# A change to a kernel

A Trainium2 kernel in raw Bass. Each change is traced through the code before it is run; then its result is given, and at the end why.

## The inputs

From the reference program:

~~~python
D_MODEL = 1024
BATCH = 1
SEQ = 256
DEPTH = 2
CHUNK = 64
Q_BLOCK = 128
NORM_EPS = 1e-6
DA_HEADS = 4
DA_HEAD_DIM = 64
DA_V_DIM = 2 * DA_HEAD_DIM
DA_WIDTH = DA_HEADS * DA_V_DIM
ROT_DIM = DA_HEAD_DIM // 4
ROPE_THETA = 500000.0
SSM_GROUP = 16
SSM_GROUPS = 16
SSM_WIDTH = SSM_GROUP * SSM_GROUPS
SSM_STATE = 64
RW_HEADS = 4
RW_HEAD_DIM = 64
RW_WIDTH = RW_HEADS * RW_HEAD_DIM
RW_DECAY_RANK = 32
RW_AAA_RANK = 32
RW_GATE_RANK = 64
RW_LN_EPS = 64e-5
MIX_WIDTH = DA_WIDTH + SSM_WIDTH + RW_WIDTH
DA_COLS = 3 * DA_WIDTH
RW_COLS = 3 * RW_WIDTH + RW_DECAY_RANK + RW_AAA_RANK + RW_GATE_RANK
IN_COLS = DA_COLS + SSM_WIDTH + RW_COLS
PEER_HEADS = 8
N_KEYS = 128
N_EXPERTS = N_KEYS * N_KEYS
PEER_KEY_DIM = 128
PEER_TOPK = 16
PEER_TOKEN_BLOCK = 128
kernel_name = 'hybrid_diffattn_s5_rwkv7_peer'
~~~

The reference program's inputs, by name, type and shape:

~~~text
x: float32 [1, 256, 1024]
positions: int32 [1, 256]
norm_mix: float32 [2, 1024]
w_in: float32 [2, 1024, 2688]
da_q_norm: float32 [2, 4, 2, 64]
da_k_norm: float32 [2, 4, 2, 64]
da_lambda: float32 [2, 4, 64]
da_subln: float32 [2, 128]
ssm_lambda_re: float32 [2, 16, 64]
ssm_lambda_im: float32 [2, 16, 64]
ssm_b_re: float32 [2, 16, 64, 16]
ssm_b_im: float32 [2, 16, 64, 16]
ssm_c_re: float32 [2, 16, 16, 64]
ssm_c_im: float32 [2, 16, 16, 64]
ssm_d: float32 [2, 16, 16]
ssm_log_dt: float32 [2, 16]
ssm_w_glu: float32 [2, 256, 256]
ssm_b_glu: float32 [2, 256]
ssm_out_norm: float32 [2, 256]
rw_mu: float32 [2, 896]
rw_decay_up: float32 [2, 32, 256]
rw_decay_w0: float32 [2, 256]
rw_aaa_up: float32 [2, 32, 256]
rw_aaa_a0: float32 [2, 256]
rw_gate_up: float32 [2, 64, 256]
rw_k_k: float32 [2, 256]
rw_k_a: float32 [2, 256]
rw_r_k: float32 [2, 4, 64]
rw_ln_w: float32 [2, 256]
rw_ln_b: float32 [2, 256]
w_out: float32 [2, 1024, 1024]
norm_ffn: float32 [2, 1024]
peer_w_q: float32 [2, 1024, 2048]
peer_sub_keys: float32 [2, 8, 2, 128, 128]
peer_u: float32 [2, 16384, 1024]
peer_v: float32 [2, 16384, 1024]
~~~

## The kernel

This version passes the check below. Parts that the changes do not touch are left out, as marked.

~~~python
import math
from contextlib import ExitStack
import numpy as np
import concourse.bass as bass
from concourse import mybir
F32 = mybir.dt.float32
I32 = mybir.dt.int32
U32 = mybir.dt.uint32
ALU = mybir.AluOpType
ACT = mybir.ActivationFunctionType
AX = mybir.AxisListType
P = 128
D_MODEL = 1024
# ... lines 14 to 17 left out
KD = D_MODEL // P
# ... lines 19 to 21 left out
HEADS = 4
HD = 64
# ... lines 24 to 130 left out
LEVELS = 7
NL = LEVELS - 1
# ... lines 133 to 155 left out
        self.sem, self.engine, self.count = sem, engine, 0
# ... lines 157 to 162 left out
def build_program(nc, A, out):
    ctx = ExitStack()
    with ctx:
        def sb(name, shape, dt=F32):
            return ctx.enter_context(nc.sbuf_tensor(name, shape, dt))
        def sem(name):
            return ctx.enter_context(nc.semaphore(name))
# ... lines 170 to 199 left out
        kT = sb("kT", [P, HEADS, SEQ])
        qT = sb("qT", [P, HEADS, P])
# ... lines 202 to 204 left out
        level = sb("level", [P, LEVELS, P])
# ... lines 206 to 208 left out
        ident = sb("ident", [P, P])
# ... lines 210 to 214 left out
        state = sb("state", [P, 2, HD])
        state0 = sb("state0", [P, 2, HD])
# ... lines 217 to 247 left out
        lam_raw4 = lam_raw.rearrange("p (a m d) -> p a m d", m=2, d=HD)
        b_t = rows[3].rearrange("p (a b c) -> p a b c", a=4, b=16)
        ti, pi, xi = (work[:, P * i:P * i + P].bitcast(I32) for i in range(3))
        mask_i = rows[6][:, 0:LEVELS * P].bitcast(I32).rearrange("p (a b) -> p a b", b=P)
        def scratch(at, shape):
            size = int(np.prod(shape))
# ... lines 254 to 259 left out
        mT, nT, rbT, rkT = (scratch(512 * i, [HEADS, P]) for i in range(4))
        inv, invT, prod = (scratch(2048 + 512 * i, [HEADS, P]) for i in range(3))
        ms = [scratch(3584 + 512 * i, [HEADS, P]) for i in range(2)]
# ... lines 263 to 267 left out
        rhs = scratch(4608, [HEADS, HD])
        sa = scratch(4864, [HEADS, HD])
# ... lines 270 to 276 left out
        bank_all = ctx.enter_context(nc.psum_tensor("bank", [P, 8, 512], F32))
        bank = [bank_all[:, i, :] for i in range(8)]
        def quad(i):
            return bank[i][:, :].rearrange("p (a t) -> p a t", t=P)
# ... lines 281 to 292 left out
            return (0, 1) if n else (4, 3)
        def v_bank(n):
            return 3 if n else 5
        def mask_banks(n):
# ... lines 297 to 302 stand in the diff
            r0, k = ROW[name]
            c = r0 + layer * k + i
            return pcol[:, c:c + 1]
        s_setup, s_small, s_b, s_late = (sem(i) for i in ("vectors_loaded", "small_loaded", "b_loaded", "late_loaded"))
# ... lines 307 to 320 left out
        halo, raw_ok, cc_ok = sem("halo"), sem("raw_ok"), sem("cc_ok")
        qk_sq, qk_ss, qk_sd, qk_ok = sem("qk_sq"), sem("qk_ss"), sem("qk_sd"), sem("qk_ok")
        v_ok, qkT_ps, qT_ok, kT_ok = sem("v_ok"), sem("qkT_ps"), sem("qT_ok"), sem("kT_ok")
# ... lines 324 to 330 stand in the diff
        gelu_ok, glu_ps, glu_th, glu_sq, gss_ps, gss_sd, mix_s = (sem(i) for i in ("gelu_ok", "glu_ps", "glu_th", "glu_sq", "gss_ps", "gss_sd", "mix_s"))
        sc_ps, max_ok, exp_ok, comb_ok, aT_ps, aT_ok = (sem(i) for i in ("sc_ps", "max_ok", "exp_ok", "comb_ok", "aT_ps", "aT_ok"))
        o_sq_ok, oss_ps, oss_sd, mix_d = (sem(i) for i in ("o_sq_ok", "oss_ps", "oss_sd", "mix_d"))
# ... lines 334 to 373 left out
        def probs_view(n):
            return wring[:, RING_AT[n, "probs"] % WRING, :].rearrange("p (m a k) -> p m a k", m=2, a=HEADS)
# ... lines 376 to 383 left out
        def _(sp):
            def load(n, name):
# ... lines 386 to 396 left out
                if name == "keys":
                    dst, src = slot.rearrange("p (a d) -> p a d", d=P), A["peer_sub_keys"][layer].rearrange("h m k d -> k (h m) d")
                elif name in OUT_NAMES:
                    k = OUT_K[name]
                    dst = slot.rearrange("p (k c) -> p k c", c=D_MODEL)
                    src = A["w_out"][layer].rearrange("(k p) n -> p k n", p=P)[:, k:k + 2, :]
                elif name == NARROW[n > 0]:
                    dst = slot[:, 0:KD * P].rearrange("p (k c) -> p k c", c=P)
                    src = A["w_in"][layer].rearrange("(k p) n -> p k n", p=P)[:, :, DA_COLS + 1024:DA_COLS + 1152]
                elif name in DA_NAMES:
                    half_, c0 = int(name[2]) % 2, DA_COL[n][f"da{int(name[2]) // 2 * 2}"]
                    k = 4 * half_
                    dst = slot.rearrange("p (k c) -> p k c", c=512)
                    src = A["w_in"][layer].rearrange("(k p) n -> p k n", p=P)[:, k:k + 4, c0:c0 + 512]
                elif n:
# ... lines 412 to 414 left out
                    dst = slot.rearrange("p (k c) -> p k c", c=512)
                    src = table.rearrange("(k p) n -> p k n", p=P)[:, k:k + 4, c0:c0 + 512]
                else:
                    table, c0 = (A["peer_w_q"][layer], 256 * int(name[1])) if name in Q_NAMES else (A["w_in"][layer], DA_COLS + 256 * int(name[2]))
                    dst = slot.rearrange("p (k c) -> p k c", c=256)
                    src = table.rearrange("(k p) n -> p k n", p=P)[:, :, c0:c0 + 256]
                sp.dma_start(dst, src).then_inc(loaded, 16)
# ... lines 422 to 431 left out
            for n, name in RPLAN[1:]:
# ... lines 433 to 446 left out
                if name == (DA_NAMES[4] if n == 0 else BC_NAMES[0]) and n % TILES == 0:
# ... lines 448 to 455 left out
                    for j, gain in enumerate(("da_q_norm", "da_k_norm")):
                        src = A[gain][layer].rearrange("h m d -> (h m d)").unsqueeze(0)
                        sp.dma_start(gain_qk[:, j, :], src.broadcast_to([P, 512])).then_inc(s_gain, 16)
                    sp.dma_start(gain_ffn[:, :], A["norm_ffn"][layer:layer + 1, :].broadcast_to([P, D_MODEL])).then_inc(s_gain, 16)
# ... lines 460 to 466 left out
        def _(pool):
# ... lines 468 to 489 left out
            pool.dma_start(lam_raw[:, :], A["da_lambda"].rearrange("l a b -> (l a b)").unsqueeze(0).broadcast_to([P, 512])).then_inc(s_lam, 16)
# ... lines 491 to 506 left out
        def _(act):
            own = Chain(s_act, act)
            A_ = nc.scalar.activation
            act.dma_start(dt_row[:, :], A["ssm_log_dt"].rearrange("l g -> (l g)").unsqueeze(0).broadcast_to([P, DEPTH * GROUPS])).then_inc(s_small, 16)
# ... lines 511 to 514 left out
            def setup_step():
# ... lines 516 to 520 left out
                A_(small[:, 0:1], eps[:, 0:1], ACT.Copy).then_inc(st_step, 1)
                act.wait_ge(st_step, 1)
            def setup_trig():
# ... lines 524 to 528 left out
                A_(small[:, 0:1], eps[:, 0:1], ACT.Copy).then_inc(st_trig, 1)
                act.wait_ge(st_trig, 1)
            def input_map():
                act.wait_ge(st_bps, 1)
                own.add(A_(bT[:, 0:2, :, :].rearrange("p a b c -> p (a b) c"), quad(6), ACT.Copy))
                A_(bT[:, 2:4, :, :].rearrange("p a b c -> p (a b) c"), quad(7), ACT.Copy).then_inc(st_input, 1)
                act.wait_ge(s_act, own.count)
                act.wait_ge(st_input, 1)
            def output_map():
                act.wait_ge(st_fill, 1)
                act.wait_ge(st_cps, 1)
                for a in range(2 * DEPTH):
                    layer, hb_ = a // 2, a % 2
                    for ri in range(2):
                        src = quad(a // 2)[:, 2 * (a % 2) + ri, :].rearrange("p (b q c) -> p b q c", q=2, c=GCH)
                        for q in range(2):
                            ps_ = slice(64 * q, 64 * q + 64)
                            own.add(A_(cT[ps_, layer, 4 * hb_:4 * hb_ + 4, ri, 16 * q:16 * q + 16], src[ps_, :, q, :], ACT.Copy,
                                       scale=-1.0 if ri else 1.0))
                act.wait_ge(s_act, own.count)
                A_(small_a[:, 31:32], eps[:, 0:1], ACT.Copy).then_inc(st_done, 1)
                act.wait_ge(st_done, 1)
            def mixing(n, layer, t):
# ... lines 552 to 555 left out
                def decays():
# ... lines 557 to 566 left out
                    A_(small_m[:, 8:9], eps[:, 0:1], ACT.Copy).then_inc(exps, 1)
# ... lines 568 to 577 left out
                def lora():
# ... lines 579 to 585 left out
                    A_(rw["g"][:, :, :], quad(3)[:, 0:2, :], ACT.Copy).then_inc(lora_ok, 1)
# ... lines 587 to 591 left out
                def qk_lengths():
                    act.wait_ge(qk_ss, n + 1)
                    A_(small_m[:, 32:48], small_m[:, 16:32], ACT.Sqrt, bias=eps[:, 0:1], scale=1.0 / HD).then_inc(qk_sd, 1)
                    act.wait_ge(qk_sd, n + 1)
                def turned_q():
                    act.wait_ge(qkT_ps, 2 * n + 1)
                    A_(qT[:, :, :], quad(qkb[0]), ACT.Copy).then_inc(qT_ok, 1)
# ... lines 599 to 612 left out
                def softmax(hp):
                    act.wait_ge(max_ok, 2 * n + hp + 1)
                    if hp == 0:
                        chunk_used(act, *RPLAN[RING_AT[n, "probs"] - WRING])
                    for m in range(2):
                        for j in range(2):
                            i = 4 * hp + 2 * m + j
                            ins = A_(probs[:, m, 2 * hp + j, 0:kv], score_banks(n, (hp,), m)[:, j, :], ACT.Exp, bias=small_a[:, 8 + i:9 + i],
                                     scale=SCALE, accum_out=small_a[:, 16 + i:17 + i])
                            if m + j < 2:
                                own.add(ins)
                    act.wait_ge(s_act, own.count)
                    ins.then_inc(exp_ok, 1)
                    act.wait_ge(exp_ok, 2 * n + hp + 1)
                def turned_probs(hp):
                    act.wait_ge(aT_ps, 2 * n + hp + 1 if n else 2)
                    aT = probs[:, 1, 2 * hp:2 * hp + 2, 0:kv].rearrange("p a (c t) -> p c a t", t=P)
                    A_(aT, bank[5][:, 0 if n else 256 * hp:2 * kv if n else 256 * hp + 256].rearrange("p (c a t) -> p c a t", a=2, t=P),
                       ACT.Copy).then_inc(aT_ok, 1)
                    act.wait_ge(aT_ok, 2 * n + hp + 1)
                def values():
                    chunk_used(act, n, "da1" if n else "da5")
                    A_(v_tok[:, t, :], bank[v_bank(n)][:, :], ACT.Copy).then_inc(v_ok, 1)
# ... lines 636 to 647 left out
                def turned_h():
                    act.wait_ge(hT_ps, 2 * n + 1)
                    for k in range(4):
                        ins = A_(h_cm[:, k, :], quad(0)[:, k, :], ACT.Copy, scale=col("norm_mix", layer, k))
# ... lines 652 to 656 left out
                def s5_fields():
                    act.wait_ge(raw_ok, 3 * n + 1)
                    for b in range(4):
                        rs = slice(32 * b, 32 * b + 32)
                        ins = A_(u4[rs, b, :, :], raw[rs, 0:2, 1:P + 1], ACT.Copy)
# ... lines 662 to 665 left out
                def lora_inputs():
                    act.wait_ge(cc_ok, n + 1)
                    own(A_(rw_lora[0:32, :], cc[0:32, 6, :], ACT.Tanh))
                    own(A_(rw_lora[32:64, :], cc[32:64, 6, :], ACT.Copy))
                    A_(rw_lora[64:128, :], cc[64:128, 6, :], ACT.Tanh, scale=0.5).then_inc(lora_a, 1)
                    act.wait_ge(lora_a, n + 1)
                def product(k):
# ... lines 673 to 678 stand in the diff
                    own.add(A_(tok[:, 0:2, :, :].rearrange("p a b t -> p (a b) t"), quad(tb), ACT.Copy))
                    act.wait_ge(s_act, own.count)
                    A_(tok[:, 2, :, :], quad(tb + 1)[:, 0:2, :], ACT.Copy).then_inc(tok_ok, 1)
                    act.wait_ge(tok_ok, n + 1)
                def solved():
                    act.wait_ge(sa_ps, n + 1)
                    A_(sa[:, :, :], bank[2][:, 0:256].rearrange("p (a t) -> p a t", t=HD), ACT.Copy).then_inc(sa_ok, 1)
                    act.wait_ge(sa_ok, n + 1)
                def deviation():
                    act.wait_ge(var_ps, n + 1)
                    A_(rw["ep"][:, :, :], quad(1)[:, 0:2, :], ACT.Sqrt, bias=eps[:, 1:2], scale=1.0 / HD).then_inc(var_sd, 1)
                    act.wait_ge(var_sd, n + 1)
                def first():
# ... lines 692 to 700 left out
                    A_(raw[:, 0:4, 1:P + 1], quad(2), ACT.Copy).then_inc(raw_ok, 1)
                    s5_fields()
                    chunk_used(act, 0, "bc3")
                    A_(raw[:, 4:8, 1:P + 1], quad(3), ACT.Copy).then_inc(raw_ok, 1)
                    chunk_used(act, 0, "bc4")
                    A_(raw[:, 8:9, 1:P + 1], quad(4)[:, 0:1, :], ACT.Copy).then_inc(raw_ok, 1)
# ... lines 707 to 712 left out
                    decays()
                    output_map()
                    squares()
                    input_map()
# ... lines 717 to 732 stand in the diff
                    solved()
                    s5_gelu()
                    s5_tanh()
                    s5_root()
# ... lines 737 to 749 left out
                A_(raw[:, 0:4, 1:P + 1], bank_all[:, 2:6, 0:P], ACT.Copy).then_inc(raw_ok, 1)
# ... lines 751 to 753 left out
                A_(raw[:, 8:9, 1:P + 1], quad(0)[:, 0:1, :], ACT.Copy).then_inc(raw_ok, 1)
                yield "da0"
                chunk_used(act, n, "bc4")
                A_(raw[:, 4:8, 1:P + 1], bank_all[:, 2:6, 0:P], ACT.Copy).then_inc(raw_ok, 1)
# ... lines 758 to 761 left out
                yield "da5"
# ... lines 763 to 774 left out
                yield "abkr"
                s5_root()
                for k in range(1, LEVELS):
                    yield f"c{k}"
# ... lines 779 to 784 stand in the diff
                        turned_probs(0)
                        softmax(1)
                    if k == 6:
                        turned_probs(1)
# ... lines 789 to 795 left out
            def normed_copied(n):
                act.wait_ge(f_h, n + 1)
                for i in range(2):
                    A_(hb_psum[n][:, i, :], normed[:, n % 2, 512 * i:512 * i + 512], ACT.Copy).then_inc(hb_ok, 1)
            def peer(n, layer, t):
                yield "fT"
                act.wait_ge(fT_ps, 2 * n + 1)
                A_(hb_cm[:, 0:4, :], quad(2), ACT.Copy).then_inc(fT_a, 1)
                act.wait_ge(fT_a, n + 1)
                def key_columns(i):
# ... lines 806 to 809 left out
                    A_(keys_cm[:, 4 * i:4 * i + 4, :], quad((0, 1, 4, 5)[i]), ACT.Copy).then_inc(key_ok, 1)
# ... lines 811 to 822 left out
                for g, heads in enumerate(TOP):
# ... lines 824 to 826 left out
                    A_(q_cm[:, 2 * heads[0]:2 * heads[-1] + 2, :], bank_all[:, b0:b0 + 2 * len(heads), 0:P] if n else quad(g % 2)[:, 0:2 * len(heads), :],
                       ACT.Copy).then_inc(pq_ok, 1)
# ... lines 829 to 832 left out
                    A_(scores[:, 2 * heads[0]:2 * heads[-1] + 2, :], score_bank(n, g)[:, 0:2 * len(heads), :], ACT.Copy,
# ... lines 834 to 850 left out
            def gather(n, q0, q1):
                for q in range(q0, q1):
                    r = q + AHEAD
                    if r < ROWS and not ON_DVE[r]:
# ... lines 855 to 858 left out
                        A_(diag[:, p % DIAGS, :], ident[:, :], ACT.Copy, scale=weight[:, slot:slot + 1]).then_inc(s_diag, 1)
# ... lines 860 to 883 left out
        def _(dve):
# ... lines 885 to 888 left out
            tt(ident[:], ti[:], pi[:], ALU.is_equal).then_inc(st_masks, 1)
# ... lines 890 to 900 left out
            def more_masks():
                levels(range(5, LEVELS))
                own(ts(head_ones[:], mask_i[:, 6, :], 0.0, None, ALU.is_equal))
                own(tt(lower0[:], lower0[:], level[:, 0, :], ALU.mult))
            def strict_levels():
                own(tt(level[:, :, :], level[:, :, :], strict[:, :].unsqueeze(1).broadcast_to([P, LEVELS, P]), ALU.mult))
# ... lines 907 to 954 left out
            def setup_input():
# ... lines 956 to 968 left out
                for ri, op in ((0, ALU.subtract), (1, ALU.add)):
                    for q in range(2):
                        ps_ = slice(64 * q, 64 * q + 64)
                        dst = bd[ps_, :, ri, :].rearrange("p a (b c) -> p a b c", c=32)[:, :, :, 16 * q:16 * q + 16]
# ... lines 973 to 975 left out
                V.tensor_copy(small_p[:, 0:1], ident[:, 0:1]).then_inc(st_bd, 1)
# ... lines 977 to 1000 left out
            def mixing(n, layer, t):
# ... lines 1002 to 1008 left out
                def s5_turn(hf):
                    dve.wait_ge(bu_ps, 2 * n + hf + 1)
                    bs = slice(4 * hf, 4 * hf + 4)
                    ec, es = (e[:, 4 * hf:4 * hf + 4, :] for e in (e_cos, e_sin))
                    re_, im_ = s5_in(n, hf)
                    tt(zin[0][:, bs, :], re_, ec, ALU.mult)
                    tt(z[0][:, bs, :], im_, es, ALU.mult)
                    tt(zin[1][:, bs, :], im_, ec, ALU.mult)
                    own.add(tt(z[1][:, bs, :], re_, es, ALU.mult))
                    dve.wait_ge(s_dve, own.count)
                    own.add(tt(zin[0][:, bs, :], zin[0][:, bs, :], z[0][:, bs, :], ALU.add))
                    dve.wait_ge(s_dve, own.count)
                    tt(zin[1][:, bs, :], zin[1][:, bs, :], z[1][:, bs, :], ALU.subtract).then_inc(z_ok, 1)
                    dve.wait_ge(z_ok, 2 * n + hf + 1)
# ... lines 1023 to 1185 left out
                def qk_sums():
                    dve.wait_ge(qk_sq, n + 1)
                    V.tensor_reduce(small_m[:, 16:32], sqs[:, :, :].rearrange("p a (b d) -> p (a b) d", d=HD), AX.X, ALU.add).then_inc(qk_ss, 1)
                    dve.wait_ge(qk_ss, n + 1)
                def qk_normed():
                    dve.wait_ge(qk_sd, n + 1)
                    own(V.reciprocal(small_m[:, 32:48], small_m[:, 32:48]))
                    for i in range(2):
                        r8 = small_m[:, 32 + 8 * i:40 + 8 * i].unsqueeze(2).broadcast_to([P, 8, HD])
                        own.add(tt(qk[:, i, :].rearrange("p (b d) -> p b d", d=HD), bank[qkb[i]][:, :].rearrange("p (b d) -> p b d", d=HD), r8, ALU.mult))
# ... lines 1196 to 1198 left out
                    r = qk[:, :, :].rearrange("p a (b d) -> p (a b) d", d=HD)
                    r1, r2 = r[:, :, 0:ROT], r[:, :, ROT:2 * ROT]
                    c8, s8 = (a[:, 16 + ROT * t:16 + ROT * t + ROT].unsqueeze(1).broadcast_to([P, 16, ROT]) for a in (cs, sn))
# ... lines 1202 to 1210 left out
                def masked_by(dst, par, src, mask):
                    own.add(tt(dst[:, 2 * par:2 * par + 2, :], src, mask.unsqueeze(1).broadcast_to([P, 2, P]), ALU.mult))
                def inverse_begun():
                    dve.wait_ge(mats, n + 1)
                    for par in range(2):
                        masked_by(mT, par, quad(par)[:, 0:2, :], strict[:, :])
                        masked_by(inv, par, quad(par)[:, 2:4, :], lower0[:, :])
                    dve.wait_ge(s_dve, own.count)
                    ib = ident[:, :].unsqueeze(1).broadcast_to([P, HEADS, P])
                    tt(inv[:, :, :], inv[:, :, :], ib, ALU.add)
                    own(tt(invT[:, :, :], mT[:, :, :], level[:, 0:1, :].broadcast_to([P, HEADS, P]), ALU.mult))
                    tt(invT[:, :, :], invT[:, :, :], ib, ALU.add).then_inc(masked, 1)
                    dve.wait_ge(masked, n + 1)
                    next_level(1)
                def rest_masked():
                    nb, kb = mask_banks(n)
                    dve.wait_ge(mats_out, n + 1)
                    for par in range(2):
                        masked_by(rkT, par, quad(kb[par])[:, 0:2, :], incl[:, :])
                        masked_by(nT, par, quad(nb[par])[:, 0:2, :], strict[:, :])
                        masked_by(rbT, par, quad(nb[par])[:, 2:4, :], incl[:, :])
                    dve.wait_ge(s_dve, own.count)
# ... lines 1233 to 1250 stand in the diff
                    ins.then_inc(rhs_ok, 1)
                    dve.wait_ge(rhs_ok, n + 1)
                def outputs():
                    dve.wait_ge(y_ps, n + 1)
                    for par in range(2):
                        ps_ = slice(64 * par, 64 * par + 64)
                        own.add(V.tensor_copy(rw["y"][ps_, :, :], quad(par)[ps_, 0:2, :]))
                    own(tt(state[:, :, :], state0[:, :, :], bank[2][:, 256:256 + P].rearrange("p (a t) -> p a t", t=HD), ALU.add))
# ... lines 1259 to 1264 left out
                def deviations():
                    dve.wait_ge(mean_ps, n + 1)
                    own(stt(rw["y"][:, :, :], quad(0)[:, 0:2, :], -1.0 / HD, rw["y"][:, :, :], ALU.mult, ALU.add))
# ... lines 1268 to 1281 left out
                def first():
# ... lines 1283 to 1301 left out
                    setup_input()
                    phase_doubling(0, 6)
                    decay()
                    products()
# ... lines 1306 to 1334 stand in the diff
                    s5_gated()
                    outputs()
                    deviations()
                    s5_normed()
                    gated()
                def beside_rows():
# ... lines 1341 to 1350 left out
                    s5_turn(0)
# ... lines 1352 to 1354 left out
                    s5_turn(1)
# ... lines 1356 to 1358 left out
                    yield "da4"
                    s5_scan(1)
                    yield "da5"
# ... lines 1362 to 1377 left out
                    yield "masked"
                    inverse_begun()
                    rest_masked()
                    for k in range(1, LEVELS):
                        yield f"c{k}"
# ... lines 1383 to 1389 stand in the diff
                            score_max((1,))
                        if k == 2:
                            combined(0)
# ... lines 1393 to 1395 left out
                    right_side()
# ... lines 1397 to 1439 left out
            def chosen(n, g):
# ... lines 1441 to 1466 left out
                for hd in heads:
                    first = tops[:, 2 * hd, :].unsqueeze(2).broadcast_to([P, TOPK, TOPK])
                    second = tops[:, 2 * hd + 1, :].unsqueeze(1).broadcast_to([P, TOPK, TOPK])
# ... lines 1470 to 1504 left out
                for c in range(TOPK):
                    ids = topf[:, b0:b1, c:c + 1].broadcast_to([P, b1 - b0, TOPK])
# ... lines 1507 to 1515 left out
            def gates(n, g):
# ... lines 1517 to 1520 left out
                own(tt(g3, g3, small_p[:, 8 + h0:8 + h1].unsqueeze(2).broadcast_to([P, h1 - h0, TOPK]), ALU.mult))
# ... lines 1522 to 1586 left out
        def _(pe):
            mm, tr = nc.tensor.matmul, nc.tensor.transpose
# ... lines 1589 to 1595 left out
            def to_columns(n, name, b0, part):
                w = chunk(n, name).rearrange("p (k c) -> p k c", c=256)
                source = hb_cm if name in Q_NAMES else h_cm
                for j in range(2):
                    for k in range(KD):
                        last = mm(quad(b0)[:, 2 * part + j, :], w[:, k, P * j:P * j + P], source[:, k, :], start=k == 0, stop=k == KD - 1)
                last.then_inc(chunk_done, 1)
            def to_four(n, name, b0):
                w, part = chunk(n, name).rearrange("p (k c) -> p k c", c=512), lower_half(name)
                source = hb_cm if name in Q_NAMES else h_cm
                for j in range(4):
                    for k in range(4):
                        last = mm(bank[b0 + j][:, 0:P], w[:, k, P * j:P * j + P], source[:, 4 * part + k, :],
                                  start=part == 0 and k == 0, stop=part == 1 and k == 3)
                last.then_inc(chunk_done, 1)
            def to_last(n):
                w = chunk(n, NARROW[n > 0])[:, 0:KD * P].rearrange("p (k c) -> p k c", c=P)
                for k in range(KD):
                    last = mm(quad(0 if n else 4)[:, 0, :], w[:, k, :], h_cm[:, k, :], start=k == 0, stop=k == KD - 1)
                last.then_inc(chunk_done, 1)
            def to_rows(n, name, b0):
                part = int(name[-1]) % 2
                w = chunk(n, name).rearrange("p (k c) -> p k c", c=512)
                for k in range(4):
                    last = mm(bank[b0][:, :], h_cm[:, 4 * part + k, :], w[:, k, :], start=part == 0 and k == 0, stop=part == 1 and k == 3)
                last.then_inc(chunk_done, 1)
            def to_model(n, name):
                w = chunk(n, name).rearrange("p (k c) -> p k c", c=D_MODEL)
                for half_ in range(2):
                    for k in range(2):
                        last = mm(bank[4 + half_][:, :], mixed[:, OUT_K[name] + k, :], w[:, k, 512 * half_:512 * half_ + 512],
# ... lines 1627 to 1630 left out
            def mixing(n, layer, t):
# ... lines 1632 to 1635 left out
                heads = [(2 * par + pr, par, pr, slice(64 * par, 64 * par + 64)) for par in range(2) for pr in range(2)]
                def s5_input(hf):
                    pe.wait_ge(u4_ok, n + 1)
                    dst = s5_in(n, hf)
                    for b in range(4):
                        for ri in range(2):
                            last = mm(dst[ri][:, b, :], bT[:, 2 * layer + hf, ri, :], u4[:, b, hf, :], start=True, stop=True)
                    last.then_inc(bu_ps, 1)
                def s5_output(halves=(0, 1)):
# ... lines 1645 to 1647 left out
                    for hf in halves:
                        for b in range(4):
                            for ri in range(2):
                                last = mm(quad(s5b)[32 * b:32 * b + 32, hf, :], cT[:, layer, 4 * hf + b, ri, :], zin[ri][:, 4 * hf + b, :],
# ... lines 1652 to 1654 left out
                def s5_glu():
                    pe.wait_ge(gelu_ok, n + 1)
                    for o in range(2):
                        for k in range(2):
                            last = mm(quad(s5b)[:, 2 + o, :], glu_w[:, k, P * o:P * o + P], yg[:, k, :], start=k == 0, stop=k == 1)
                    last.then_inc(glu_ps, 1)
                def s5_sum():
                    pe.wait_ge(glu_sq, n + 1)
                    for k in range(2):
                        last = mm(bank[s5b][:, 0:P], ones[:, :], yg[:, k, :], start=k == 0, stop=k == 1)
                    last.then_inc(gss_ps, 1)
                def score_pair(hp):
                    if n and hp == 0:
                        pe.wait_ge(tok_ok, n + 1)
                    elif n:
                        pe.wait_ge(exp_ok, 2 * n + 1)
                    for m in range(2):
                        for j in range(2):
                            ms_ = slice(64 * m, 64 * m + 64)
                            last = mm(score_banks(n, (hp,), m)[:, j, :], qT[ms_, 2 * hp + j, :], kT[ms_, 2 * hp + j, 0:kv], start=True, stop=True)
                    last.then_inc(sc_ps, 1)
                def turn_probs(hp):
# ... lines 1677 to 1679 left out
                    for c in range(t + 1):
                        for j in range(2):
                            last = tr(quad(5)[:, 2 * (c if n else hp) + j, :], probs[:, 0, 2 * hp + j, P * c:P * c + P], ident[:, :])
                    last.then_inc(aT_ps, 1)
                def lora():
                    pe.wait_ge(s_late, 16 * LATE_LOADS * (layer + 1))
                    pe.wait_ge(lora_in, n + 1)
                    for b in range(2):
                        bs = slice(P * b, P * b + P)
                        mm(bank[2][:, bs], lora_w[0:32, bs], rw_lora[0:32, :], start=True, stop=True)
                        mm(bank[5][:, bs], lora_w[32:64, bs], rw_lora[32:64, :], start=True, stop=True)
                        mm(bank[3][:, bs], lora_w[64:128, bs], rw_lora[64:128, :], start=True, stop=True)
                    pe.wait_ge(kk_sq, n + 1)
                    mm(bank[3][:, 256:512], head_ones[:, :], rw["k2"][:, :, :].rearrange("p b t -> p (b t)"), start=True, stop=True).then_inc(lora_ps, 1)
                def o_length():
                    pe.wait_ge(o_sq_ok, n + 1)
                    mm(bank[4][:, :], ones[:, :], normed[:, n % 2, 0:512], start=True, stop=True).then_inc(oss_ps, 1)
                def attend():
                    pe.wait_ge(aT_ok, 2 * n + 2)
                    for hd in range(HEADS):
                        for c in range(t + 1):
                            last = mm(quad(3)[:, hd, :], v_tok[:, c, P * hd:P * hd + P], probs[:, 1, hd, P * c:P * c + P], start=c == 0, stop=c == t)
                    last.then_inc(chunk_done, 1)
                def turned_h():
                    for k in range(KD):
                        last = tr(quad(k // 4)[:, k % 4, :], normed[:, n % 2, P * k:P * k + P], ident[:, :])
                        if k % 4 == 3:
                            last.then_inc(hT_ps, 1)
                def setup_turns():
# ... lines 1709 to 1711 left out
                    tr(bank[0][:, NROWS:NROWS + TILES], pos_r[:, :], ident[0:TILES, 0:TILES])
                    tr(bank[0][:, 0:NROWS], prow[:, :], ident[0:NROWS, 0:NROWS]).then_inc(st_prow, 1)
                    pe.wait_ge(h_ok, 1)
                    for k in (4, 5, 6, 7):
                        tr(quad(1)[:, k % 4, :], normed[:, 0, P * k:P * k + P], ident[:, :])
                    pe.wait_ge(st_pcol, 1)
                    for k in range(4):
                        last = tr(quad(0)[:, k, :], normed[:, 0, P * k:P * k + P], ident[:, :])
                    last.then_inc(hT_ps, 2)
                def b_turns():
                    pe.wait_ge(s_b, 16 * B_LOADS)
                    for ri in range(2):
                        flat = b_flat[ri][0:32, :].rearrange("p (a h) -> p a h", h=GCH)
                        for h in range(GCH):
                            last = tr(bank[6 + ri][:, 32 * h:32 * h + 32], flat[:, :, h], ident[0:32, 0:32])
                    last.then_inc(st_b, 1)
                def c_turns():
                    pe.wait_ge(s_c, 16 * C_LOADS)
                    for i in range(4):
                        for ri in range(2):
                            last = tr(quad(i // 2)[:, 2 * (i % 2) + ri, :], c_raw[:, ri, i, :], ident[:, :])
                    last.then_inc(st_cps, 1)
                def bd_turns():
                    pe.wait_ge(st_bd, 1)
                    for i in range(4):
                        for ri in range(2):
                            last = tr(quad(6 + i // 2)[:, 2 * (i % 2) + ri, :], bd[:, i, ri, :], ident[:, :])
                    last.then_inc(st_bps, 1)
                def qk_turns():
                    pe.wait_ge(qk_ok, n + 1)
                    for i in range(2):
                        for hd in range(HEADS):
                            last = tr(quad(qkb[i])[:, hd, :], qk[:, i, P * hd:P * hd + P], ident[:, :])
                        last.then_inc(qkT_ps, 1)
                def pair_products(pairs):
                    for banks, at, left, right in pairs:
                        for par in range(2):
                            ps_ = slice(64 * par, 64 * par + 64)
                            for pr in range(2):
                                last = mm(quad(banks[par])[:, at + pr, :], rw[left][ps_, pr, :], rw[right][ps_, pr, :], start=True, stop=True)
# ... lines 1752 to 1757 left out
                def token_turns():
                    tb = tok_bank(n)
                    pe.wait_ge(all_masked, n + 1)
                    for i, src in enumerate((cc[:, 4:6, :], rw["bm"], rw["km"])):
                        for b in range(2):
# ... lines 1763 to 1793 stand in the diff
                def outputs():
                    pe.wait_ge(sa_ok, n + 1)
                    for i, par, pr, ps_ in heads:
                        dst = quad(par)[ps_, pr, :]
                        mm(dst, state0[ps_, pr, :], rw["rp"][ps_, pr, :], start=True, stop=False)
                        mm(dst, sa[:, i, :], rbT[:, i, :], start=False, stop=False)
                        mm(dst, tok[:, 0, pr, ps_], rkT[:, i, :], start=False, stop=True)
                        dst = bank[2][ps_, 256 + HD * pr:256 + HD * pr + HD]
                        mm(dst, tok[:, 1, pr, ps_], sa[:, i, :], start=True, stop=False)
                        last = mm(dst, tok[:, 2, pr, ps_], tok[:, 0, pr, ps_], start=False, stop=True)
                    last.then_inc(y_ps, 1)
                def means():
                    pe.wait_ge(y_ok, n + 1)
                    mm(bank[2][:, 0:256], head_ones[:, :], rw["rk"][:, :, :].rearrange("p b t -> p (b t)"), start=True, stop=True)
                    mm(bank[0][:, 0:256], head_ones[:, :], rw["y"][:, :, :].rearrange("p b t -> p (b t)"), start=True, stop=True).then_inc(mean_ps, 1)
                def variances():
                    pe.wait_ge(dev_ok, n + 1)
                    mm(bank[1][:, 0:256], head_ones[:, :], rw["kk"][:, :, :].rearrange("p b t -> p (b t)"), start=True, stop=True).then_inc(var_ps, 1)
                def first():
# ... lines 1813 to 1824 left out
                    to_rows(0, "da0", qkb[0])
                    to_rows(0, "da1", qkb[0])
                    pe.wait_ge(lora_ok, 1)
                    pe.wait_ge(kk_sd, 1)
                    to_rows(0, "da2", qkb[1])
                    bd_turns()
                    to_rows(0, "da3", qkb[1])
# ... lines 1832 to 1834 left out
                    pe.wait_ge(st_input, 1)
                    pe.wait_ge(lora_ok, 1)
                    pe.wait_ge(kk_sd, 1)
                    outer_products()
# ... lines 1839 to 1850 stand in the diff
                    score_pair(0)
                    score_pair(1)
                    level_update(3)
# ... lines 1854 to 1869 stand in the diff
                    pe.wait_ge(z_ok, 2)
                    s5_output()
                    outputs()
# ... lines 1873 to 1904 left out
                s5_input(0)
                yield "da0"
                pe.wait_ge(raw_ok, 3 * n + 3)
                s5_input(1)
                to_rows(n, "da0", v_bank(n))
                yield "da1"
                to_rows(n, "da1", v_bank(n))
                yield "da2"
                pe.wait_ge(z_ok, 2 * n + 1)
                to_rows(n, "da2", qkb[0])
                yield "da3"
                to_rows(n, "da3", qkb[0])
                yield "da4"
                pe.wait_ge(z_ok, 2 * n + 2)
                pe.wait_ge(v_ok, n + 1)
                lora()
                to_rows(n, "da4", qkb[1])
                yield "da5"
                to_rows(n, "da5", qkb[1])
# ... lines 1924 to 1942 left out
                for k in range(1, LEVELS):
# ... lines 1944 to 1958 left out
                right_side()
# ... lines 1960 to 1978 left out
            def peer(n, layer, t):
                def turn_keys(i):
                    keys = chunk(n, "keys").rearrange("p (a d) -> p a d", d=P)
                    for b in range(4):
                        last = tr(quad((0, 1, 4, 5)[i])[:, b, :], keys[:, 4 * i + b, :], ident[:, :])
# ... lines 1984 to 1987 left out
                def turn_half(i):
                    pe.wait_ge(f_g, 2 * n + i + 1)
                    for k in range(4 * i, 4 * i + 4):
                        last = tr(quad(2 + i)[:, k % 4, :], normed[:, n % 2, P * k:P * k + P], ident[:, :])
# ... lines 1992 to 2003 left out
                def key_scores(g):
# ... lines 2005 to 2010 left out
                    for b in range(2 * len(heads)):
                        i = 2 * heads[0] + b
                        last = mm(score_bank(n, g)[:, b, :], q_cm[:, i, :], keys_cm[:, i, :], start=True, stop=True)
# ... lines 2014 to 2033 left out
            def gather(n, q0, q1):
                for q in range(q0, q1):
# ... lines 2036 to 2047 left out
                    mm(bank[7][:, :], d, row[:, 512:1024], start=first, stop=end).then_inc(s_pe_used, 1)
# ... lines 2049 to 2079 left out
~~~

## The check

Each version is built for the chip and then run in the instruction-level simulator with its race detector on. The run must end, and the outputs must be finite and agree with the reference within bounds. A version can fail by a data race, a semaphore race, a deadlock, NaN or inf, wrong values, a read of memory that it has not written, or a refusal by the build. The simulator fills memory that was never written with NaN and refuses most reads of bytes that still belong to an earlier tile. The race detector takes semaphore waits and drains, with what follows from them, as order. Queue order serves between TensorE's matmuls and transposes, except in the row-tile case below; on another engine it does not order a compute instruction's write after an earlier compute instruction's read, whatever the distance. It also counts as data races, when nothing orders them, two engines on one PSUM bank and 32-partition quadrant, reads included; two matmuls from different row tiles of one tiling mode into one bank and quadrant; and two Pool instructions in which different Q7 cores both read or both write the same 16 partitions, the cores being counted from each operand's start partition. A wait on an engine's compute instruction covers its earlier compute instructions. Most reads of SBUF or PSUM bytes last written under another tensor's name are refused, padding included.

## Change 1, to the kernel above

~~~diff
--- before.py
+++ after.py
@@ -297,6 +297,8 @@
             return ((2, 3), (4, 5)) if n else ((2, 5), (6, 7))
         def tok_bank(n):
             return 4 if n else 6
+        def rhs_half(n, par):
+            return bank[par if n else 6 + par][:, 0:P]
         def s5_bank(n):
             return 6 if n == 0 else 4
         def col(name, layer, i):
@@ -324,7 +326,7 @@
         lora_a, lora_in, lora_ps, lora_ok = sem("lora_a"), sem("lora_in"), sem("lora_ps"), sem("lora_ok")
         kk_sq, kk_sd, cum_ok, exps = sem("kk_sq"), sem("kk_sd"), sem("cum_ok"), sem("exps")
         abkr, mats, mats_out, masked, all_masked, tr_ps, tok_ok = sem("abkr"), sem("mats"), sem("mats_out"), sem("masked"), sem("all_masked"), sem("tr_ps"), sem("tok_ok")
-        ms_ok, pr_ps, pr_ok, up_ps, up_ok = sem("ms_ok"), sem("pr_ps"), sem("pr_ok"), sem("up_ps"), sem("up_ok")
+        ms_ok, pr_ps, pr_ok, up_ps, inv_ok, invT_ok = (sem(i) for i in ("ms_ok", "pr_ps", "pr_ok", "up_ps", "inv_ok", "invT_ok"))
         rhs_ps, rhs_ok, sa_ps, sa_ok, y_ps, y_ok = (sem(i) for i in ("rhs_ps", "rhs_ok", "sa_ps", "sa_ok", "y_ps", "y_ok"))
         mean_ps, dev_ok, var_ps, var_sd, rk_ok, mix_r = (sem(i) for i in ("mean_ps", "dev_ok", "var_ps", "var_sd", "rk_ok", "mix_r"))
         u4_ok, bu_ps, z_ok, xs_ok, sy_ps, sy_ok = sem("u4_ok"), sem("bu_ps"), sem("z_ok"), sem("xs_ok"), sem("sy_ps"), sem("sy_ok")
@@ -673,6 +675,11 @@
                     act.wait_ge(pr_ps, NL * n + k)
                     A_(prod[:, :, :], quad(0), ACT.Copy).then_inc(pr_ok, 1)
                     act.wait_ge(pr_ok, NL * n + k)
+                def updated(k):
+                    act.wait_ge(up_ps, NL * n + k)
+                    if k < NL:
+                        A_(inv[:, :, :], quad(1), ACT.Copy).then_inc(inv_ok, 1)
+                    A_(invT[:, :, :], quad(2), ACT.Copy).then_inc(invT_ok, 1)
                 def tokens():
                     tb = tok_bank(n)
                     act.wait_ge(tr_ps, n + 1)
@@ -717,16 +724,22 @@
                     qk_lengths()
                     product(1)
                     tokens()
+                    updated(1)
                     product(2)
+                    updated(2)
                     turned_q()
                     product(3)
+                    updated(3)
+                    softmax(0)
                     product(4)
-                    softmax(0)
+                    updated(4)
+                    softmax(1)
                     product(5)
+                    updated(5)
                     values()
-                    softmax(1)
                     turned_probs(0)
                     product(6)
+                    updated(6)
                     turned_probs(1)
                     o_squares()
                     o_roots()
@@ -779,6 +792,8 @@
                     product(k)
                     if k == 1:
                         tokens()
+                    yield f"d{k}"
+                    updated(k)
                     if k == 2:
                         softmax(0)
                     if k == 4:
@@ -1233,18 +1248,14 @@
                     V.tensor_copy(small_m[:, 13:14], eps[:, 0:1]).then_inc(all_masked, 1)
                     dve.wait_ge(all_masked, n + 1)
                 def next_level(k):
+                    if k > 2:
+                        dve.wait_ge(pr_ps, NL * n + k - 2)
                     joined(k).then_inc(ms_ok, 1)
                     dve.wait_ge(ms_ok, NL * n + k)
-                def level_done(k):
-                    dve.wait_ge(up_ps, NL * n + k)
-                    if k < LEVELS - 1:
-                        own(tt(inv[:, :, :], inv[:, :, :], quad(1), ALU.add))
-                    tt(invT[:, :, :], invT[:, :, :], quad(2), ALU.add).then_inc(up_ok, 1)
-                    dve.wait_ge(up_ok, NL * n + k)
                 def right_side():
                     dve.wait_ge(rhs_ps, n + 1)
                     for par in range(2):
-                        ins = V.tensor_copy(rhs[:, 2 * par:2 * par + 2, :], bank[par][:, 0:P].rearrange("p (a t) -> p a t", t=HD))
+                        ins = V.tensor_copy(rhs[:, 2 * par:2 * par + 2, :], rhs_half(n, par).rearrange("p (a t) -> p a t", t=HD))
                         if par == 0:
                             own.add(ins)
                     dve.wait_ge(s_dve, own.count)
@@ -1306,29 +1317,23 @@
                     qk_sums()
                     inverse_begun()
                     rest_masked()
+                    next_level(2)
                     qk_normed()
-                    next_level(2)
-                    level_done(1)
                     next_level(3)
+                    s5_turn(0)
                     turned_k()
-                    level_done(2)
                     next_level(4)
-                    s5_turn(0)
                     s5_scan(0)
-                    level_done(3)
                     score_max((0, 1))
+                    next_level(5)
                     s5_turn(1)
-                    next_level(5)
-                    level_done(4)
                     next_level(6)
                     s5_scan(1)
                     combined(0)
                     combined(1)
-                    level_done(5)
                     s5_back_re()
-                    level_done(6)
+                    right_side()
                     s5_back_im()
-                    right_side()
                     o_scale()
                     attended()
                     s5_skip()
@@ -1383,7 +1388,6 @@
                         if k < NL:
                             next_level(k + 1)
                         yield f"d{k}"
-                        level_done(k)
                         if k == 1:
                             score_max((0,))
                         if k == 3:
@@ -1763,31 +1767,39 @@
                             last = tr(quad(tb + i // 2)[:, 2 * (i % 2) + b, :], src[:, b, :], ident[:, :])
                     last.then_inc(tr_ps, 1)
                 def level_product(k):
+                    if k == 1:
+                        pe.wait_ge(masked, n + 1)
+                    mm(quad(0), ident[:, :], ident[:, :].unsqueeze(1).broadcast_to([P, HEADS, P]), start=True, stop=False)
                     if k > 1:
-                        pe.wait_ge(up_ok, NL * n + k - 1)
-                    else:
-                        pe.wait_ge(masked, n + 1)
+                        pe.wait_ge(inv_ok, (NL - 1) * n + k - 1)
                     pe.wait_ge(ms_ok, NL * n + k)
                     for i in range(HEADS):
-                        last = mm(quad(0)[:, i, :], ms[k % 2][:, i, :], inv[:, i, :], start=True, stop=True)
+                        last = mm(quad(0)[:, i, :], ms[k % 2][:, i, :], inv[:, i, :], start=False, stop=i == HEADS - 1)
                     last.then_inc(pr_ps, 1)
                 def level_update(k):
+                    if k > 1:
+                        pe.wait_ge(invT_ok, NL * n + k - 1)
                     pe.wait_ge(pr_ok, NL * n + k)
+                    if k < NL:
+                        for i in range(HEADS):
+                            mm(quad(1)[:, i, :], invT[:, i, :], prod[:, i, :], start=True, stop=True)
                     for i in range(HEADS):
-                        if k < LEVELS - 1:
-                            mm(quad(1)[:, i, :], invT[:, i, :], prod[:, i, :], start=True, stop=True)
                         last = mm(quad(2)[:, i, :], prod[:, i, :], invT[:, i, :], start=True, stop=True)
                     last.then_inc(up_ps, 1)
                 def right_side():
-                    pe.wait_ge(up_ok, NL * n + NL)
+                    if n:
+                        pe.wait_ge(invT_ok, NL * n + NL)
+                    else:
+                        pe.wait_ge(z_ok, 2)
                     pe.wait_ge(tok_ok, n + 1)
                     for i, par, pr, ps_ in heads:
-                        dst = bank[par][:, HD * pr:HD * pr + HD]
+                        dst = rhs_half(n, par)[:, HD * pr:HD * pr + HD]
                         mm(dst, rw["al"][ps_, pr, :], state0[ps_, pr, :], start=True, stop=False)
                         last = mm(dst, nT[:, i, :], tok[:, 0, pr, ps_], start=False, stop=True)
                     last.then_inc(rhs_ps, 1)
                 def solve():
                     pe.wait_ge(rhs_ok, n + 1)
+                    pe.wait_ge(invT_ok, NL * n + NL)
                     for i, par, pr, ps_ in heads:
                         last = mm(bank[2][:, HD * i:HD * i + HD], invT[:, i, :], rhs[:, i, :], start=True, stop=True)
                     last.then_inc(sa_ps, 1)
@@ -1839,12 +1851,12 @@
                     level_product(1)
                     token_turns()
                     level_update(1)
-                    to_rows(0, "da4", v_bank(0))
+                    pe.wait_ge(tok_ok, 1)
+                    s5_input(0)
                     level_product(2)
                     qk_turns()
                     level_update(2)
-                    pe.wait_ge(tok_ok, 1)
-                    s5_input(0)
+                    to_rows(0, "da4", v_bank(0))
                     level_product(3)
                     pe.wait_ge(qT_ok, 1)
                     pe.wait_ge(kT_ok, 1)
@@ -1854,16 +1866,16 @@
                     pe.wait_ge(z_ok, 1)
                     s5_input(1)
                     level_product(4)
+                    to_rows(0, "da5", v_bank(0))
                     level_update(4)
-                    to_rows(0, "da5", v_bank(0))
                     level_product(5)
                     level_update(5)
+                    right_side()
                     pe.wait_ge(v_ok, 1)
                     turn_probs(0)
                     turn_probs(1)
                     level_product(6)
                     level_update(6)
-                    right_side()
                     attend()
                     o_length()
                     solve()
~~~

### Trace

1. Hunks in order.
 - `rhs_half(n, par)`: right-side bank is `par` for n>0, and 6 or 7 for n=0, columns 0:128.
 - Semaphores: `up_ok` goes; `inv_ok` and `invT_ok` come.
 - ACT gains `updated(k)`: copies bank 1 to `inv` (k<6) and bank 2 to `invT`.
 - ACT `first()` and the later-tile loop call `updated`; the loop also gains `yield f"d{k}"`.
 - DVE: `level_done` goes; `next_level` waits `pr_ps` for k>2; `right_side` reads `rhs_half`.
 - DVE `first()` is reordered; the later loop loses `level_done`.
 - PE: `level_product` adds an identity matmul into bank 0 and accumulates; `level_update` waits `invT_ok`; `right_side` and `solve` change waits; `first()` is reordered.

2. Algebra. Before, `prod = ms.T @ inv`, with `inv` and `invT` increased by `invT.T @ prod` and `prod.T @ invT`. Now `prod = I + ms.T @ inv`. Since `invT.T` is `inv`, bank 1 holds `inv + inv·ms.T·inv`. Bank 2 holds `(I + X).T @ invT = invT + X.T @ invT`. Copying replaces adding, so the values agree. At k=6 only `invT` is needed, and both sides use `if k < NL` with NL=6.

3. Does accumulation in bank 0 hold? `mm(quad(0), ident, ident...broadcast, start=True, stop=False)` writes 512 fp32 columns, exactly one 2 KiB bank. Its first-flag clears the bank's bits and the write sets them on all columns. Four 128-column matmuls with `start=False` then add to it once each. The Trainium skill's PSUM page says the last-flag has no observable effect on hardware, so `stop=i == HEADS - 1` costs nothing there. `ident` is the DVE tile that many earlier transposes read. The moving operand is 4×128 with a zero step, read from SBUF, within the 512 limit.

4. Is bank 0 free when the identity matmul is issued before the `inv_ok` wait? For k=1, `pe.wait_ge(masked, n + 1)` stands first and covers DVE's reads of banks 0 and 1. For k=2, `level_update(1)` already waited `pr_ok` 1, the completion of ACT's read of bank 0. The k=6 case is the same with `pr_ok` 5. Closed by `pe.wait_ge(pr_ok, NL * n + k)`.

5. Counts. `inv_ok` gets 5 per tile and `invT_ok` 6. On n=0, product 2 waits `inv_ok` 1 and product 6 waits 5. On n=1, product 2 waits 5+1=6, ACT's first increment of that tile; product 6 waits 10. Update 2 on n=1 waits `invT_ok` 7 and `solve` waits 12. All match. Each semaphore has one incrementing engine.

6. Hazards on `inv`, `invT` and `prod`. ACT overwrites `inv` and `invT` after `up_ps` k, the last matmul of update k, which covers PE's reads in product k and update k. Update k+1 writes bank 1 after product k+1 waited `inv_ok` k, and bank 2 after `invT_ok` k. `prod` is rewritten after `pr_ps` k+1, issued after update k. ACT's successive writes of `inv` are ordered through `inv_ok`, PE and `pr_ps`. The next tile's `inverse_begun` follows `y_ps`, which follows `solve` and its `invT_ok` wait. Closed.

7. Hazard on `ms[k % 2]`. `next_level(3)` overwrites what product 1 reads and waits `pr_ps` 1; `next_level(6)` waits `pr_ps` 4. For k=1 and 2 of a later tile, the previous readers precede `y_ps`, awaited in DVE's `outputs()`. The body of `joined` is left out.

8. Banks 6 and 7 on tile 0. They carry the tokens, then the S5 inputs. `s5_in` is left out, but when the old `s5_input(0)` ran, levels held 0 to 2, q/k turns held 4 and 3, and `da4` was open in 5, leaving 6 and 7. The new `s5_input(0)` follows `pe.wait_ge(tok_ok, 1)`. `s5_input(1)` follows `z_ok` 1, and the new `right_side` follows `z_ok` 2, after `s5_turn(1)` has read. Does `s5_output` into bank 6 overrun DVE's read of the right side? It is issued after `solve`, which waited `rhs_ok`. Closed.

9. Right-side row tiles: par 0 uses rows 0:64 into bank 6, and par 1 uses rows 64:128 into bank 7. The `nT` matmul is full height. No pair of row tiles of one mode shares a bank. On later tiles, banks 0 and 1 are free through `pr_ok` 6 and `inv_ok` 5.

10. Bank 5: `da4` moves behind update 2 and `da5` behind product 4. Nothing printed writes bank 5 between them; DVE's mask read ended at `all_masked`, awaited in `token_turns`. `values()` reads it before PE's `v_ok` wait and the probability turns.

11. Tile 0 by hand, for a cycle.
 - PE product 1, tokens, update 1 (`pr_ok` 1), `tok_ok`, S5 input 0, product 2 (`inv_ok` 1, ACT after tokens; `ms_ok` 2, DVE before `qk_normed`).
 - `qk_turns` needs `qk_ok`, independent of `da4`. Update 2 needs `pr_ok` 2.
 - Product 3 needs `ms_ok` 3, on `pr_ps` 1. Scores need `qT_ok`, after ACT `updated(2)`, and `kT_ok`, after S5 turn 0, whose input is already issued.
 - Update 3, `z_ok` 1, S5 input 1, product 4 (`inv_ok` 3 precedes ACT softmax 0; DVE level 4 needs `pr_ps` 2). `da5` is reached without ACT's softmax.
 - ACT softmax 0 and 1 need DVE `score_max`, which needs only scores. Product 5 and update 5 follow.
 - PE `right_side` needs `z_ok` 2. DVE reaches it after level 5 (`pr_ps` 3).
 - Turns need `v_ok` (ACT after `updated(5)`) and DVE's `combined`, before DVE waits `rhs_ps`.
 - ACT `turned_probs(0)` needs both turns, issued before product 6. Update 6, attend, o_length and solve follow. No cycle.

12. Later tiles. ACT now blocks at update k before `softmax(0)` (k=2) and `softmax(1)` (k=4). Could PE wait on those exponentials before issuing that update? PE's loop body is left out, so the exact place of `score_pair(1)` and the turns is unseen. The added `yield f"d{k}"` stands before `updated(k)`, as DVE's did before `level_done(k)`, so row work for that label comes first. DVE's `next_level(k+1)` waits only product k−1.

13. Moved DVE work. `s5_turn(0)` now precedes `turned_k`; could `z` or `zin` share bytes with `qk`? Declarations are left out, but later tiles run the S5 turns before q/k work. `right_side` now writes `rhs` before `s5_back_im`, whose temporaries are left out; the scratch views give `rhs` words 4608 to 4863, separate from `ms` (ending 4607) and `sa`.

14. Weighing: no printed line yields a fault. The riskiest new access is the right side in banks 6 and 7 on tile 0, closed by `pe.wait_ge(z_ok, 2)` and by `solve` before `s5_output`. What remains open is the unseen PE order on later tiles, where a deadlock would be the first fault, and the bytes behind `s5_back_im`. The forecast is a pass.

Verdict before the run: it passes the check (chance of passing: 82 in 100).

### Result

The version passed the check. It also gave the right result on a Trainium2 chip.

## Why change 1 passed

A near version failed with a data race:

~~~text
PsumBankConflict: PSUM bank conflict (core 0): PE WRITE(bank) and the earlier PE WRITE(bank) both use PSUM bank 7, partitions 0-31, and nothing orders them: the earlier instruction is PE instruction #287 and engine PE is only synchronized with PE instructions through #276. PSUM collision: two Tensor Engine matmuls from different row tiles (stationary operands at SBUF partitions 0 and 64, tiling mode 64x128) write the same PSUM bank quadrant (partitions 0-127 and 0-127) without ordering. The PE array runs different row tiles of one tiling mode concurrently; on trn2 this is NRT error 1004 (PSUM_COLLISION) at 4 or more fp32 columns per matmul and silently wrong sums at 1-2 columns.
[cut]
~~~

From that version to this one:

~~~diff
--- before.py
+++ after.py
@@ -299,5 +299,5 @@
             return 4 if n else 6
         def rhs_half(n, par):
-            return bank[par][:, 0:P] if n else bank[7][:, P * par:P * par + P]
+            return bank[par if n else 6 + par][:, 0:P]
         def s5_bank(n):
             return 6 if n == 0 else 4
~~~

On tile 0 the right side is most exposed in its choice of PSUM banks. `mm(dst, rw["al"][ps_, pr, :], state0[ps_, pr, :], start=True, stop=False)` contracts over partitions 0:64 for par 0 and 64:128 for par 1, so the two pars are different row tiles of one mode. `return bank[par if n else 6 + par][:, 0:P]` gives par 0 bank 6 and par 1 bank 7.

The near version had `bank[7][:, P * par:P * par + P]` for tile 0, which put both pars in bank 7 with only their columns apart. Its message reports stationary operands at SBUF partitions 0 and 64, tiling mode 64x128, both writing bank 7. The pair is likely the par 0 and par 1 `al` matmuls. The full-height `nT` matmul between them was not accepted as order.

The deciding rule is in the message and on the Trainium skill's PSUM page: different row tiles of one tiling mode may not write one bank and quadrant without ordering, and disjoint columns do not help.

Reuse of the banks is closed by `pe.wait_ge(z_ok, 2)`, after DVE has read the S5 inputs, and by `pe.wait_ge(rhs_ok, n + 1)` in `solve`, before `s5_output` writes bank 6. The merged identity in bank 0 holds because one `start=True` matmul covers all 512 columns before four `start=False` matmuls add to it.

The trace in hindsight. The forecast was right. Step 9 decided the case the near version failed on: par 0 in bank 6, par 1 in bank 7. Steps 3, 5, 8 and 11 closed the accumulation, the counts, the reuse of banks 6 and 7, and tile 0's order. 

Step 14 ranked the reuse of banks 6 and 7 as riskiest and passed over the row-tile split, which step 9 had closed. Step 12 rested on PE's loop body, which is left out, and step 13 on unseen declarations and `s5_back_im`; its remark about later tiles did not close the tile 0 overlap. The run settles both doubts for this version: no deadlock and no race was reported.

To carry over. When a change moves matmul outputs to other PSUM banks, list each matmul's stationary start partition beside its bank: half-height matmuls of one tiling mode at partitions 0 and 64 that write the same partition quadrant need separate banks or an order between them, and disjoint columns of one bank are not enough.
